# A change to a kernel

A Trainium2 kernel in Tile. Each change is traced through the code before it is run; then its result is given, and at the end why.

## The inputs

From the reference program:

~~~python
D_MODEL = 1024
BATCH = 1
SEQ = 2048
DEPTH = 1
DEC_BATCH = 8
DEC_SEQ = 1
PAST_LEN = 16384
PAGE_SIZE = 128
D_A = D_MODEL
H_A = 4
DH_A = D_A // H_A
CONV_W = 4
D_B = D_MODEL
G_B = 4
DG_B = D_B // G_B
CHUNK = 128
D_PLE = 256
EPS = 1e-6
IN_SPLITS = (2 * D_A, D_A, D_A, D_A, H_A, H_A, D_B, D_B, D_B, D_MODEL, D_MODEL)
N_IN = 5 * D_A + 2 * H_A + 3 * D_B + 2 * D_MODEL
kernel_name = 'hybrid_mlstm_chunkmlp_decode_step'
_drawn_inputs = setup_inputs
def setup_inputs(seed: int = 0) -> dict:
    key = jax.random.key(seed)
    ks = jax.random.split(key, 32)
    def nrm(k, shape, s):
        return jax.random.normal(k, shape, jnp.float32) * s
    b_gates = jnp.concatenate([
        nrm(ks[10], (DEPTH, H_A), 0.1),
        jnp.linspace(3.0, 6.0, H_A, dtype=jnp.float32)[None, :] + nrm(ks[11], (DEPTH, H_A), 0.1)], axis=-1)
    return {
        'x_prompt': nrm(ks[0], (BATCH, SEQ, D_MODEL), 1.0),
        'x_sample': nrm(ks[1], (DEC_BATCH, DEC_SEQ, D_MODEL), 1.0),
        'state_C': nrm(ks[2], (DEPTH, DEC_BATCH, H_A, DH_A, DH_A), DH_A ** -0.5),
        'state_n': nrm(ks[3], (DEPTH, DEC_BATCH, H_A, DH_A), DH_A ** -0.5),
        'state_m': nrm(ks[4], (DEPTH, DEC_BATCH, H_A), 1.0),
        'state_conv': nrm(ks[5], (DEPTH, DEC_BATCH, CONV_W - 1, 2 * D_A), 1.0),
        'p_prompt': nrm(ks[6], (DEPTH, BATCH, SEQ, D_PLE), 1.0),
        'p_sample': nrm(ks[7], (DEPTH, DEC_BATCH, DEC_SEQ, D_PLE), 1.0),
        'g_pre': 1.0 + nrm(ks[8], (DEPTH, D_MODEL), 0.01),
        'w_in': nrm(ks[9], (DEPTH, D_MODEL, N_IN), D_MODEL ** -0.5),
        'b_gates': b_gates,
        'conv_w': nrm(ks[12], (DEPTH, CONV_W, 2 * D_A), CONV_W ** -0.5),
        'conv_b': nrm(ks[13], (DEPTH, 2 * D_A), 0.01),
        'g_head': 1.0 + nrm(ks[14], (DEPTH, D_A), 0.01),
        'g_lnv': 1.0 + nrm(ks[15], (DEPTH, D_B), 0.01),
        'b_lnv': nrm(ks[16], (DEPTH, D_B), 0.01),
        'w_s': nrm(ks[17], (DEPTH, G_B, CHUNK, CHUNK), CHUNK ** -0.5),
        'b_s': 1.0 + nrm(ks[18], (DEPTH, G_B, CHUNK), 0.1),
        'w_pa': nrm(ks[19], (DEPTH, D_A, D_MODEL), D_A ** -0.5),
        'w_pb': nrm(ks[20], (DEPTH, D_B, D_MODEL), D_B ** -0.5),
        'w_out': nrm(ks[21], (DEPTH, D_MODEL, D_MODEL), D_MODEL ** -0.5),
        'g_post': 1.0 + nrm(ks[22], (DEPTH, D_MODEL), 0.01),
        'w_ple': nrm(ks[23], (DEPTH, D_PLE, D_MODEL), D_PLE ** -0.5),
        'w_ple_gate': nrm(ks[24], (DEPTH, D_MODEL, D_MODEL), D_MODEL ** -0.5),
        'g_ple': 1.0 + nrm(ks[25], (DEPTH, D_MODEL), 0.01),
    }
def setup_inputs(seed=0):
    import zlib
    import numpy as np
    out = dict(_drawn_inputs(seed))
    spreads = {}
    factors = {'g_pre': 3.068,
     'g_head': 157.601,
     'g_lnv': 121.122,
     'b_lnv': 114.766,
     'g_post': 132.468,
     'g_ple': 200.0,
     'conv_b': 8.0,
     'b_s': 4.024}
    for name, (base, spread) in spreads.items():
        noise = np.random.default_rng([zlib.crc32(name.encode()), seed]).standard_normal(out[name].shape)
        drawn = base * np.exp(spread * noise) if base else spread * noise
        out[name] = __import__('jax').numpy.asarray(drawn.astype(out[name].dtype))
    for name, factor in factors.items():
        out[name] = (out[name] * factor).astype(out[name].dtype)
    return out
~~~

## The kernel

This version passes the check below. Parts that the changes do not touch are left out, as marked.

~~~python
from contextlib import ExitStack
import concourse.bass as bass
import concourse.tile as tile
from concourse import mybir
from concourse._compat import with_exitstack
from concourse.masks import make_identity
F32 = mybir.dt.float32
F32R = mybir.dt.float32r
AF = mybir.ActivationFunctionType
ALU = mybir.AluOpType
AX = mybir.AxisListType
PSUM = bass.MemoryType.PSUM
P = 128
D = 1024
K = D // P
H = 4
DH = 256
DV = DH + 2
NB = 8
SEQ = 2048
CH = 128
TP = 512
NC = TP // CH
NP = SEQ // TP
NS = 8
TPS = TP + NS
EPS = 1e-6
NEG = -1.0e30
C_Q, C_K, C_V, C_O, C_ZA = 0, 1024, 2048, 3072, 4096
C_IG, C_FG = 5120, 5124
C_U, C_VB, C_ZB, C_GA, C_GB = 5128, 6152, 7176, 8200, 9224
class Src:
    def __init__(self, hi, lo):
        self.hi, self.lo = hi, lo
    def get(self, k, low, a, b):
        return (self.lo if low else self.hi)[k // 2][:, k % 2, a:b]
@with_exitstack
def tile_layer(ctx: ExitStack, tc: tile.TileContext, I, O):
    nc = tc.nc
    V, S, G, T = nc.vector, nc.scalar, nc.gpsimd, nc.tensor
    cp = ctx.enter_context(tc.tile_pool(name="const", bufs=1))
    hp = ctx.enter_context(tc.tile_pool(name="hT", bufs=8))
    pp = ctx.enter_context(tc.tile_pool(name="p4", bufs=24))
    wp = ctx.enter_context(tc.tile_pool(name="w", bufs=3))
    tp = ctx.enter_context(tc.tile_pool(name="t2", bufs=9))
    sp = ctx.enter_context(tc.tile_pool(name="small", bufs=2))
    pa = ctx.enter_context(tc.tile_pool(name="acc", bufs=8, space=PSUM))
    dp = ctx.enter_context(tc.tile_pool(name="scratch", bufs=1, space=bass.MemoryType.DRAM))
    def const(shape, name, dt=F32):
        return cp.tile(shape, dt, tag=name, name=name)
    def piece(shape, dt=F32, name="pc"):
        return pp.tile(shape, dt, tag="p4", name=name)
    def tmp(shape=(P, 524), name="tmp"):
        return tp.tile(list(shape), F32, tag="t2", name=name)
    def acc(shape=(P, 512), name="acc"):
        return pa.tile(list(shape), F32, tag="acc", name=name)
    def smp(shape=(P, 512), name="smp"):
        return pa.tile(list(shape), F32, tag="acc", name=name)
    def small(shape, name):
        return sp.tile(list(shape), F32, tag=name, name=name)
    def once(shape, name):
        return sp.tile(list(shape), F32, tag=name, name=name, bufs=1)
    def load(out, in_):
        nc.sync.dma_start(out=out, in_=in_)
    def store(out, in_):
        nc.sync.dma_start(out=out, in_=in_)
    def copy(out, in_, scale=None):
        if scale is None:
            S.activation(out, in_, AF.Copy)
        else:
            S.activation(out, in_, AF.Copy, scale=scale)
    def sub_hi(eng, lo, full, hi):
        eng.tensor_tensor(lo, full, hi.bitcast(F32), op=ALU.subtract)
    qa, qb, qc = [], [], []
    def advance(q):
        while q:
            try:
                next(q[0])
                return
            except StopIteration:
                q.pop(0)
    def pump():
        advance(qa)
        advance(qb)
        advance(qc)
    def drain(q):
        while q:
            advance(q)
# ... lines 89 to 99 left out
    bg = const([P, 8], "bg")
    wgraw = const([P, K, 8], "wgraw")
    wmT = const([P, H, P], "wmT")
    biasT = const([P, K, P], "biasT")
# ... lines 104 to 108 left out
    svd = dp.tile([NS, D], F32, tag="svd", name="svd")
    mds = [dp.tile([H, TP], F32, tag=f"md{i}", name=f"md{i}") for i in range(2)]
    def consts_vecs():
        vrow = tmp([104, P], "vrow")
        load(vrow[0:8, :], I["g_pre"].rearrange("o (k p) -> (o k) p", p=P))
        load(vrow[8:16, :], I["g_head"].rearrange("o (k p) -> (o k) p", p=P))
        load(vrow[16:24, :], I["g_lnv"].rearrange("o (k p) -> (o k) p", p=P))
        load(vrow[24:40, :], I["conv_b"].rearrange("o (k p) -> (o k) p", p=P))
        load(vrow[40:104, :], I["conv_w"].rearrange("o j (k p) -> (o j k) p", p=P))
        vps = smp()
        T.transpose(vps[:, 0:104], vrow[0:104, :], ident[0:104, 0:104])
        V.tensor_copy(vecs, vps[:, 0:104])
    def consts_a():
        load(bg, I["b_gates"][0].partition_broadcast(P))
        G.memset(ones, 1.0)
        G.memset(zrow, 0.0)
        G.memset(rows, 0.0)
        G.memset(mask, 0.0)
        G.affine_select(out=mask, in_=mask, compare_op=ALU.is_ge, fill=NEG, base=0,
                        pattern=[[1, P]], channel_multiplier=-1)
        G.memset(cext, 0.0)
        G.memset(halo, 0.0)
        G.memset(mcar, 0.0)
    def consts_b():
        wsr = tmp([P, H, P], "wsr")
        load(wsr, I["w_s"][0].rearrange("g t s -> t g s"))
        for g in range(H):
            G.affine_select(out=wsr[:, g, :], in_=wsr[:, g, :], compare_op=ALU.is_ge, fill=0.0, base=0,
                            pattern=[[-1, P]], channel_multiplier=1)
        blv = piece([P, D])
        load(blv, I["b_lnv"][0].partition_broadcast(P))
        bsr = tmp([1, H, P], "bsr")
        load(bsr, I["b_s"][0:1])
        yield
        yield
# ... lines 144 to 152 left out
                T.matmul(bps[:, j, :], blv[:, d * P:(d + 1) * P], wmT[:, d // 2, :], start=True, stop=False)
                T.matmul(bps[:, j, :], ones[0:1, :], bsr[0:1, d // 2, :], start=False, stop=True)
            V.tensor_copy(biasT[:, 4 * jj:4 * jj + 4, :], bps)
            yield
    def pow_rstd(out, ms):
        G.tensor_scalar(out, ms, EPS, None, op0=ALU.add)
        G.tensor_tensor(out, out, mhalf[0:out.shape[0], 0:out.shape[1]], op=ALU.pow)
    def sumsq(x, acc_out, n, scale):
        rws = x.shape[0]
        junk = tmp(name="junk")
        S.activation(junk[0:rws, 0:n], x, AF.Square, scale=scale, accum_out=acc_out)
    low = [G]
    def split_w(raw, shape, eng=None):
        hi = wp.tile([P] + shape, F32R, tag="whi", name="whi", bufs=2)
        lo = wp.tile([P] + shape, F32R, tag="wlo", name="wlo", bufs=2)
        copy(hi, raw)
        sub_hi(eng or low[0], lo, raw, hi)
        return hi, lo
    def wunit(w, k0, nk, c0, nw, extra=None, eng=None):
        ne = 0 if extra is None else 8
        raw = wp.tile([P, nk, nw + ne], F32, tag="wraw", name="wraw")
        load(raw[:, :, 0:nw], w[k0 * P:(k0 + nk) * P, c0:c0 + nw].rearrange("(k p) c -> p k c", p=P))
        if ne:
            G.tensor_copy(raw[:, :, nw:nw + ne], extra[:, k0:k0 + nk, :])
        return split_w(raw, [nk, nw + ne], eng)
    def segs(p):
        return [(0, 256), (256, TPS)] if p == 0 else [(0, TP)]
    def gemm_feat(w, c0, src, p):
        hi, lo = wunit(w, 0, K, c0, P)
        out = [(acc(), a, b) for a, b in segs(p)]
        for k in range(K):
            for wt, low in ((hi, 0), (hi, 1), (lo, 0)):
                for t, a, b in out:
                    T.matmul(t[:, 0:b - a], wt[:, k, :], src.get(k, low, a, b),
                             start=(k == 0 and wt is hi and not low), stop=(k == K - 1 and wt is lo))
        return [(t[:, 0:b - a], a, b) for t, a, b in out]
    def gemm_tok(w, c0, src, slhs, nk=K, extra=None, pre=None):
        n = 256 + (0 if extra is None else 8)
        if extra is None:
            out = [acc([P, 2, 256]) for _ in range(2)]
            tiles = [out[c // 2][:, c % 2, :] for c in range(NC)]
        else:
            out = None
            tiles = [acc([P, n]) for _ in range(NC)]
        so = smp([40, n]) if slhs is not None else None
        step = min(4, nk)
        if pre:
            for c in range(NC):
                for kk in range(nk):
                    hi, lo = pre[kk // step]
                    for xl, wt in ((0, hi), (0, lo), (1, hi)):
                        T.matmul(tiles[c], src.get(kk, xl, c * CH, (c + 1) * CH), wt[:, kk % step, :],
                                 start=(kk == 0 and not xl and wt is hi), stop=(kk == nk - 1 and xl == 1))
        for k0 in range(0, nk, step):
            hi, lo = pre[k0 // step] if pre else wunit(w, k0, step, c0, 256, extra)
            for c in range(NC) if not pre else ():
                for k in range(step):
                    kk = k0 + k
                    for xl, wt in ((0, hi), (0, lo), (1, hi)):
                        T.matmul(tiles[c], src.get(kk, xl, c * CH, (c + 1) * CH), wt[:, k, :],
                                 start=(kk == 0 and not xl and wt is hi and (c % 2 == 0 or out is None)),
                                 stop=(kk == nk - 1 and xl == 1 and (c % 2 == 1 or out is None)))
            if slhs is not None:
                for k in range(step):
                    kk = k0 + k
                    for wt in (hi, lo):
                        T.matmul(so, slhs[:, kk, :], wt[:, k, :],
                                 start=(kk == 0 and wt is hi), stop=(kk == nk - 1 and wt is lo))
            if k0 + step < nk:
                pump()
        return tiles, out, so
    def samp_sum(dst, so, c0=0, n=256):
        t = tmp(name="ssum")
        copy(t[0:NS, 0:n], so[32:40, c0:c0 + n])
        V.tensor_tensor(dst, so[0:NS, c0:c0 + n], t[0:NS, 0:n], op=ALU.add)
    def new_src(pool, tag):
        hi = [pool.tile([P, 2, TPS], F32R, tag=tag, name=f"{tag}h") for _ in range(4)]
        lo = [pool.tile([P, 2, TPS], F32R, tag=tag, name=f"{tag}l") for _ in range(4)]
        return Src(hi, lo)
    def samp_split(src, full, npc=4):
        for j in range(npc):
            hi, lo = src.hi[j][:, :, TP:TPS], src.lo[j][:, :, TP:TPS]
            copy(hi, full[:, 2 * j:2 * j + 2, :])
            sub_hi(V, lo, full[:, 2 * j:2 * j + 2, :], hi)
    def samp_lhs(src, npc=4, tag="slhs"):
        t = sp.tile([P, 2 * npc, 40], F32R, tag=tag, name=tag, bufs=1)
        V.memset(t.bitcast(F32), 0.0)
        for j in range(npc):
            V.tensor_copy(t[:, 2 * j:2 * j + 2, 0:8], src.hi[j][:, :, TP:TPS].bitcast(F32))
            V.tensor_copy(t[:, 2 * j:2 * j + 2, 32:40], src.lo[j][:, :, TP:TPS].bitcast(F32))
        return t
    def samp_T(dst, x, n):
        t = smp([P, n, NS])
        for k in range(n):
            T.transpose(t[:, k, :], x[0:NS, k * P:(k + 1) * P], ident[0:NS, 0:NS])
        V.tensor_copy(dst, t)
    def split_T(dst, t, kk, c):
        for i in range(2):
            j = 2 * kk + i
            hi = dst.hi[j][:, :, c * CH:(c + 1) * CH]
            copy(hi, t[:, 2 * i:2 * i + 2, :])
            sub_hi(V, dst.lo[j][:, :, c * CH:(c + 1) * CH], t[:, 2 * i:2 * i + 2, :], hi)
    def hprep(p, src):
        ss = small([P, NC + 1, 2], "hss")
        ms = small([P, NC + 1], "hms")
        rs = small([P, NC + 1], "hrs")
        gp = None
        for c in range(NC + (1 if p == 0 else 0)):
            n = P if c < NC else NS
            x = piece([P, D], name="x")
            load(x[0:n], I["x_prompt"][0, p * TP + c * CH:p * TP + (c + 1) * CH, :] if c < NC
                 else I["x_sample"][:, 0, :])
            if gp is None:
                gp = piece([P, D], name="gp")
                load(gp, I["g_pre"][0].partition_broadcast(P))
            for i in range(2):
                sumsq(x[0:n, i * 512:(i + 1) * 512], ss[0:n, c, i:i + 1], 512, 1.0 / 32.0)
            V.tensor_tensor(ms[0:n, c:c + 1], ss[0:n, c, 0:1], ss[0:n, c, 1:2], op=ALU.add)
            pow_rstd(rs[0:n, c:c + 1], ms[0:n, c:c + 1])
            V.scalar_tensor_tensor(x[0:n], x[0:n], rs[0:n, c:c + 1], gp[0:n], op0=ALU.mult, op1=ALU.mult)
            yield
            if c < NC:
                for kk in range(2):
                    t = smp([P, 4, P])
                    for k in range(4):
                        T.transpose(t[:, k, :], x[:, (4 * kk + k) * P:(4 * kk + k + 1) * P], ident)
                    split_T(src, t, kk, c)
            else:
                xt = once([P, K, NS], "xst")
                samp_T(xt, x, K)
                samp_split(src, xt)
            yield
    class Gates:
        pass
    def gates(p, tiles, so, gt):
        n = NC + (1 if p == 0 else 0)
        gs = small([P, NC + 1, 8], "gs")
# ... lines 290 to 299 left out
        V.tensor_scalar(z, e, 2.0, None, op0=ALU.add)
        V.reciprocal(z, z)
        V.tensor_tensor(z, z, e, op=ALU.mult)
        V.tensor_tensor(w, z, z, op=ALU.mult)
# ... lines 304 to 306 left out
        V.scalar_tensor_tensor(q, q, 1.0, z, op0=ALU.add, op1=ALU.mult)
        V.tensor_scalar(xf, xf, 0.0, None, op0=ALU.min)
# ... lines 309 to 318 left out
        for c in range(NC):
            sl = slice(c * CH, (c + 1) * CH)
            V.tensor_tensor_scan(fc[:, sl], ones[0:H, :], lfp[:, sl], 0.0, op0=ALU.mult, op1=ALU.add)
        V.tensor_tensor(rows[0:H, :], igp, fc, op=ALU.subtract)
        for c in range(NC):
            sl = slice(c * CH, (c + 1) * CH)
            last = (c + 1) * CH - 1
            V.tensor_tensor_scan(mm[:, sl], zrow, rows[0:H, sl], mc[:, c:c + 1], op0=ALU.add, op1=ALU.max)
            V.tensor_tensor(mc[:, c + 1:c + 2], fc[:, last:last + 1], mm[:, last:last + 1], op=ALU.add)
        V.tensor_copy(mcar, mc[:, NC:NC + 1])
        for c in range(NC):
            sl = slice(c * CH, (c + 1) * CH)
            V.tensor_scalar(rows[32:32 + H, sl], mm[:, sl], -1.0, mc[:, c:c + 1], op0=ALU.mult, op1=ALU.add)
        V.scalar_tensor_tensor(rows[64:64 + H, :], fc, -1.0, mm, op0=ALU.mult, op1=ALU.subtract)
        nm = tmp(name="gn")[0:H, 0:TP]
        V.tensor_scalar(nm, mm, -1.0, None, op0=ALU.mult)
        md = mds[p % 2]
        store(md, nm)
        dt = [piece([P, 2, TP], name="dt") for _ in range(2)]
        for i in range(2):
            load(dt[i], md[2 * i:2 * i + 2, :].partition_broadcast(P))
        gt.d = [dt[h // 2][:, h % 2, :] for h in range(H)]
        if p == 0:
            sm = once([NS, H], "smm")
            load(sm, I["state_m"][0])
            t, mn, ar = once([NS, H], "sgt"), once([NS, H], "smn"), once([NS, 3, H], "sar")
            V.tensor_tensor(t, gs[0:NS, NC, 4:8], sm, op=ALU.add)
# ... lines 346 to 364 left out
        at = small([P, NC, H], "at")
# ... lines 366 to 372 left out
        gt.fst = small([P, H, NC], "fst")
        S.activation(gt.fst, fps, AF.Exp)
        yield
        for h in range(H):
            d = gt.d[h]
            for c in range(NC):
                dc = d[:, c * CH:(c + 1) * CH]
                V.scalar_tensor_tensor(dc, dc, at[:, c, h:h + 1], mask, op0=ALU.add, op1=ALU.add)
            S.activation(d, d, AF.Exp)
            if h % 2:
                yield
    def conv(p, ct, src, dst, kscale):
        out = gemm_feat(I["w_in"][0], ct * P, src, p)
        raw, y, sg = tmp(name="raw"), tmp(name="y"), tmp(name="sg")
        G.tensor_copy(raw[:, 0:3], halo[:, ct, :])
        for t, a, b in out:
            copy(raw[:, 3 + a:3 + b], t)
        V.tensor_scalar(y[:, 0:TP], raw[:, 0:TP], convw[:, 0, ct:ct + 1], convb[:, ct:ct + 1],
                        op0=ALU.mult, op1=ALU.add)
        for j in range(1, 4):
            V.scalar_tensor_tensor(y[:, 0:TP], raw[:, j:j + TP], convw[:, j, ct:ct + 1], y[:, 0:TP],
                                   op0=ALU.mult, op1=ALU.add)
        G.tensor_copy(halo[:, ct, :], raw[:, TP:TP + 3])
        if p == 0:
            G.tensor_copy(sqk[:, ct, :], raw[:, 3 + TP:3 + TPS])
        S.activation(sg[:, 0:TP], y[:, 0:TP], AF.Sigmoid)
        if kscale is None:
            V.tensor_tensor(dst, y[:, 0:TP], sg[:, 0:TP], op=ALU.mult)
        else:
            V.scalar_tensor_tensor(dst, y[:, 0:TP], kscale, sg[:, 0:TP], op0=ALU.mult, op1=ALU.mult)
    def out_gate(p, ct, src, dst):
        so, sz = tmp(name="so"), tmp(name="sz")
        n = TPS if p == 0 else TP
        for t, a, b in gemm_feat(I["w_in"][0], C_O + ct * P, src, p):
            S.activation(so[:, a:b], t, AF.Sigmoid)
        pump()
        for t, a, b in gemm_feat(I["w_in"][0], C_ZA + ct * P, src, p):
            S.activation(sz[:, a:b], t, AF.Sigmoid)
            V.scalar_tensor_tensor(sz[:, a:b], t, ghead[:, ct:ct + 1], sz[:, a:b], op0=ALU.mult, op1=ALU.mult)
        G.tensor_tensor(dst, sz[:, 0:TP], so[:, 0:TP], op=ALU.mult)
        if p == 0:
            V.tensor_tensor(sgate[:, ct, :], sz[:, TP:TPS], so[:, TP:TPS], op=ALU.mult)
        pump()
    def split_to(hi, lo, full, eng):
        copy(hi, full)
        sub_hi(eng, lo, full, hi)
    def attention(h, q, k, g, v, gt, ya):
        vh, vl = v
        def split_c():
            hi = tp.tile([P, 2, DV], F32R, tag="t2", name="ch")
            lo = tp.tile([P, 2, DV], F32R, tag="t2", name="cl")
            split_to(hi, lo, cext[:, h], V)
            return hi, lo
        def mm3(out, terms):
            n = len(terms)
            for i, (a, b) in enumerate(terms):
                T.matmul(out, a, b, start=(i == 0), stop=(i == n - 1))
        sps = smp([P, NC, CH])
        for c in range(NC):
            for kt in range(2):
                sl = slice(c * CH, (c + 1) * CH)
                T.matmul(sps[:, c, :], k[:, kt, sl], q[:, kt, sl], start=(kt == 0), stop=(kt == 1))
        kh, kl = piece([P, NC, DH], F32R, "kwh"), piece([P, NC, DH], F32R, "kwl")
        for cc in range(NC // 2):
            kps = smp([P, 2, DH])
            for c in range(2):
                for kt in range(2):
                    c0 = (2 * cc + c) * CH
                    T.transpose(kps[:, c, kt * P:(kt + 1) * P], k[:, kt, c0:c0 + CH], ident)
            for c in range(2):
                cg = 2 * cc + c
# ... lines 444 to 449 left out
        sh, sl_ = (tp.tile([P, TP], F32R, tag="t2", name=nm) for nm in ("sdh", "sdl"))
        split_to(sh, sl_, sd, V)
        qh, ql = piece([P, 2, TP], F32R, "qh"), piece([P, 2, TP], F32R, "ql")
        split_to(qh, ql, q, V)
        ch, cl = split_c()
        yield
        num = piece([P, NC, DV], name="num")
        ss = small([P, NC], "ass")
        for c in range(NC):
            sl = slice(c * CH, (c + 1) * CH)
            p1 = smp([P, DV])
            mm3(p1, [(sh[:, sl], vh[:, c, :]), (sh[:, sl], vl[:, c, :]), (sl_[:, sl], vh[:, c, :])])
            copy(num[:, c, :], p1)
            cur = ch, cl
# ... lines 464 to 469 left out
            p2 = smp([P, DV])
            mm3(p2, [(x[:, kt, sl], y[:, kt, :]) for x, y in ((qh, cur[0]), (ql, cur[0]), (qh, cur[1]))
                     for kt in range(2)])
            V.scalar_tensor_tensor(num[:, c, :], p2, gt.wt[:, c, h:h + 1], num[:, c, :], op0=ALU.mult, op1=ALU.add)
            sumsq(num[:, c, 0:DH], ss[:, c:c + 1], DH, 1.0 / 16.0)
            if c < NC - 1:
                ch, cl = split_c()
# ... lines 477 to 482 left out
        V.tensor_tensor(u, rc, rc, op=ALU.mult)
        V.tensor_tensor(u, u, ss, op=ALU.mult)
        pow_rstd(ab, u)
        V.tensor_tensor(rc, rc, ab, op=ALU.mult)
# ... lines 487 to 497 left out
    class BranchA:
        pass
    def v_unit(A, h, pre=None):
        p = A.p
        tiles, pairs, so = gemm_tok(I["w_in"][0], C_V + h * DH, A.src, A.slhs, extra=wgraw if h == 0 else None,
# ... lines 503 to 520 left out
    def branch_start(p, src, pre=None):
        A = BranchA()
        A.p, A.src, A.gt, A.v = p, src, Gates(), []
        A.slhs = samp_lhs(src) if p == 0 else None
        v_unit(A, 0, pre)
        return A
    def branch_a(A):
        p, src, gt, vs = A.p, A.src, A.gt, A.v
        ya = Src([], [])
# ... lines 530 to 566 left out
    def sample_conv_state(st):
        store(O["conv_sample"][0, :, 0:2, :], I["state_conv"][0, :, 1:3, :])
        src = I["state_conv"][0].rearrange("b j c -> (b j) c")
# ... lines 570 to 574 left out
        for i in range(4):
# ... lines 576 to 579 left out
            yield
    def sample_head(h, st, gt, ya):
        def half(x):
            return x.rearrange("p (i k) b -> p i k b", i=2)[:, :, 2 * h:2 * h + 2, :]
        hd = slice(h * DH, (h + 1) * DH)
        vb, cs = [], []
        def load_state(i):
            c = piece([P, 2, 2, DH], name="cs")
            for b in range(2):
                load(c[:, b], I["state_C"][0, 2 * i + b, h].rearrange("(t p) v -> p t v", p=P))
            cs.append(c)
            if i % 2 == 0:
                v = piece([P, 4, DH], name="vb")
                load(v, svd[2 * i:2 * i + 4, hd].partition_broadcast(P))
                vb.append(v)
        def update_state(i):
            for b in range(2):
                bb = 2 * i + b
                copy(cs[i][:, b], cs[i][:, b], scale=gt.sb[:, 0, h, bb:bb + 1])
                for kt in range(2):
                    V.scalar_tensor_tensor(cs[i][:, b, kt, :], vb[i // 2][:, bb % 4, :], kd[:, kt, bb:bb + 1],
                                           cs[i][:, b, kt, :], op0=ALU.mult, op1=ALU.add)
                store(O["C_sample"][0, bb, h].rearrange("(t p) v -> p t v", p=P), cs[i][:, b])
# ... lines 603 to 623 left out
        V.tensor_tensor(y, y, t, op=ALU.mult)
# ... lines 625 to 634 left out
        V.tensor_tensor(nn, nn, kd, op=ALU.add)
        V.tensor_tensor(pr, nn, qs, op=ALU.mult)
# ... lines 637 to 649 left out
        ab, rc, ss = small([NS, 1], "sab"), small([NS, 1], "src"), small([NS, 1], "sss")
# ... lines 651 to 657 left out
        for i in range(4):
# ... lines 659 to 662 left out
            for b in range(2):
                bb = 2 * i + b
                for kt in range(2):
                    T.matmul(hps, qm[:, kt, bb, :], cs[i][:, b, kt, :], start=(bb == 0 and kt == 0),
                             stop=(bb == NS - 1 and kt == 1))
            if i < 3:
                yield
        hs = tmp([NS, DH], "hs")
        V.tensor_scalar(hs, hps, rc, None, op0=ALU.mult)
        sumsq(hs, ss, DH, 1.0 / 16.0)
        pow_rstd(ab, ss)
        V.tensor_scalar(hs, hs, ab, None, op0=ALU.mult)
        yield
        yt = small([P, 2, NS], "syt")
        samp_T(yt, hs, 2)
        V.tensor_tensor(yt, yt, sgate[:, 2 * h:2 * h + 2, :], op=ALU.mult)
        hi, lo = ya.hi[h][:, :, TP:TPS], ya.lo[h][:, :, TP:TPS]
        copy(hi, yt)
        sub_hi(V, lo, yt, hi)
        yield
    def b_norm(p, src, slhs):
        xh = [piece([P, NC, 256], name="xh") for _ in range(4)]
        st = small([P, NC + 1, 4, 6], "bst")
        mv = small([P, NC + 1, 2], "bmv")
        rs = small([P, NC + 1], "brs")
        xs = [tmp([NS, 512], "xs") for _ in range(2)] if p == 0 else None
        for u in range(4):
            tiles, pairs, so = gemm_tok(I["w_in"][0], C_VB + u * 256, src, slhs)
            for i in range(2):
                copy(xh[u][:, 2 * i:2 * i + 2, :], pairs[i])
# ... lines 693 to 707 left out
        if p == 0:
            sm = once([P, K, NS], "smix")
            qc.append(sample_b(xs, st, mv, rs, sm))
        return xh, sm
    def sample_b(xs, st, mv, rs, sm):
        V.bn_aggr(mv[0:NS, NC, :], st[0:NS, NC].rearrange("p u s -> p (u s)"))
        pow_rstd(rs[0:NS, NC:NC + 1], mv[0:NS, NC, 1:2])
        w0 = once([P, 2, H], "w0")
        load(w0[:, 0, :], I["w_s"][0, :, 0, 0].partition_broadcast(P))
        load(w0[:, 1, :], I["b_s"][0, :, 0].partition_broadcast(P))
        for i in range(2):
            cs = slice(i * 512, (i + 1) * 512)
            gl, bl = tmp([NS, 512], "gl"), tmp([NS, 512], "bl")
            load(gl, I["g_lnv"][0, cs].partition_broadcast(NS))
            load(bl, I["b_lnv"][0, cs].partition_broadcast(NS))
            x = xs[i]
            V.tensor_scalar(x, x, mv[0:NS, NC, 0:1], rs[0:NS, NC:NC + 1], op0=ALU.subtract, op1=ALU.mult)
            V.tensor_tensor(x, x, gl, op=ALU.mult)
            V.tensor_tensor(x, x, bl, op=ALU.add)
            store(O["chunk_v_sample"][0, :, 0, cs], x)
        yield
        for i in range(2):
            samp_T(sm[:, 4 * i:4 * i + 4, :], xs[i], 4)
        for g in range(H):
            V.tensor_scalar(sm[:, 2 * g:2 * g + 2, :], sm[:, 2 * g:2 * g + 2, :], w0[:, 0, g:g + 1],
                            w0[:, 1, g:g + 1], op0=ALU.mult, op1=ALU.add)
        yield
    def b_gate(p, src, xh, sm, yb):
        w = I["w_in"][0]
        n = TPS if p == 0 else TP
        for j in range(K):
            gb = tmp(name="gb")
            for t, a, b in gemm_feat(w, C_ZB + j * P, src, p):
                S.activation(gb[:, a:b], t, AF.Sigmoid)
                V.tensor_tensor(gb[:, a:b], t, gb[:, a:b], op=ALU.mult)
            pump()
            for t, a, b in gemm_feat(w, C_U + j * P, src, p):
                V.tensor_tensor(gb[:, a:b], t, gb[:, a:b], op=ALU.mult)
            pump()
            mps = smp([P, NC, CH])
            for c in range(NC):
                T.matmul(mps[:, c, :], xh[j // 2][:, c, (j % 2) * P:(j % 2 + 1) * P], wmT[:, j // 2, :],
                         start=True, stop=True)
            y = tmp(name="yb")
            V.scalar_tensor_tensor(y[:, 0:TP].rearrange("p (c t) -> p c t", c=NC), mps, glnv[:, j:j + 1],
                                   biasT[:, j, :].unsqueeze(1).broadcast_to([P, NC, CH]),
                                   op0=ALU.mult, op1=ALU.add)
            if p == 0:
                V.tensor_copy(y[:, TP:TPS], sm[:, j, :])
            G.tensor_tensor(y[:, 0:n], y[:, 0:n], gb[:, 0:n], op=ALU.mult)
            split_to(yb.hi[j // 2][:, j % 2, 0:n], yb.lo[j // 2][:, j % 2, 0:n], y[:, 0:n], V)
    def merge_a(p, src, ya):
        ma = [piece([P, 2, TPS], name="ma") for _ in range(4)]
        for e in range(K):
            sa = tmp(name="sa")
            for t, a, b in gemm_feat(I["w_in"][0], C_GA + e * P, src, p):
                S.activation(sa[:, a:b], t, AF.Sigmoid)
            for t, a, b in gemm_feat(I["w_pa"][0], e * P, ya, p):
                V.tensor_tensor(ma[e // 2][:, e % 2, a:b], t, sa[:, a:b], op=ALU.mult)
            pump()
        return ma
    def merge_b(p, src, yb, ma, mg):
        n = TPS if p == 0 else TP
        for e in range(K):
            sb = tmp(name="sbm")
            for t, a, b in gemm_feat(I["w_in"][0], C_GB + e * P, src, p):
                S.activation(sb[:, a:b], t, AF.Sigmoid)
            for t, a, b in gemm_feat(I["w_pb"][0], e * P, yb, p):
                V.tensor_tensor(sb[:, a:b], t, sb[:, a:b], op=ALU.mult)
            G.tensor_tensor(sb[:, 0:n], sb[:, 0:n], ma[e // 2][:, e % 2, 0:n], op=ALU.add)
            split_to(mg.hi[e // 2][:, e % 2, 0:n], mg.lo[e // 2][:, e % 2, 0:n], sb[:, 0:n], V)
            pump()
    def rms_tail(ss, rs, n):
        ms = small([P, NC + 1], "oms")
        V.tensor_reduce(ms[:, 0:NC], ss[:, 0:NC, :], axis=AX.X, op=ALU.add)
        pow_rstd(rs[:, 0:NC], ms[:, 0:NC])
        if n > NC:
            V.tensor_reduce(ms[0:NS, NC:], ss[0:NS, NC:, :], axis=AX.X, op=ALU.add)
            pow_rstd(rs[0:NS, NC:], ms[0:NS, NC:])
    def tok_norm(w, src, slhs, gam, dst, ss, u, nk=K):
        cs = slice(u * 256, (u + 1) * 256)
        tiles, pairs, so = gemm_tok(w, u * 256, src, slhs, nk)
        for c in range(NC):
            sumsq(tiles[c], ss[:, c, u:u + 1], 256, 1.0 / 32.0)
            V.tensor_tensor(dst[c][:, cs], tiles[c], gam[:, cs], op=ALU.mult)
        if so is not None:
            samp_sum(dst[NC][0:NS, cs], so)
            sumsq(dst[NC][0:NS, cs], ss[0:NS, NC, u:u + 1], 256, 1.0 / 32.0)
            V.tensor_tensor(dst[NC][0:NS, cs], dst[NC][0:NS, cs], gam[0:NS, cs], op=ALU.mult)
    def pprep(p, pt):
        n = NC + (1 if p == 0 else 0)
        pr = []
        for c in range(n):
            m = P if c < NC else NS
            t = tmp([P, 256], "prow")
            load(t[0:m], I["p_prompt"][0, 0, p * TP + c * CH:p * TP + (c + 1) * CH, :] if c < NC
                 else I["p_sample"][0, :, 0, :])
            pr.append(t)
        yield
        for c in range(n):
            if c < NC:
                t = smp([P, 2, P])
                for k in range(2):
                    T.transpose(t[:, k, :], pr[c][:, k * P:(k + 1) * P], ident)
                hi = pt.hi[0][:, :, c * CH:(c + 1) * CH]
                copy(hi, t)
                sub_hi(V, pt.lo[0][:, :, c * CH:(c + 1) * CH], t, hi)
            else:
                f = once([P, 2, NS], "pst")
                samp_T(f, pr[c], 2)
                samp_split(pt, f, 1)
            yield
    def out_phase(p, mg, pt, mid):
        n = NC + (1 if p == 0 else 0)
        ss, rs = small([P, NC + 1, 4], "oss"), small([P, NC + 1], "ors")
        sl = samp_lhs(mg) if p == 0 else None
        x1 = [piece([P, D], name="x1") for _ in range(n)]
        gpost = piece([P, D], name="gpost")
        load(gpost, I["g_post"][0].partition_broadcast(P))
        ss2, rs2 = small([P, NC + 1, 4], "oss2"), small([P, NC + 1], "ors2")
        pg = [piece([P, D], name="pg") for _ in range(n)]
        gple = piece([P, D], name="gple")
        load(gple, I["g_ple"][0].partition_broadcast(P))
        sl2 = samp_lhs(pt, 1, "slhp") if p == 0 else None
        late = p == NP - 1
        for u in range(4):
            tok_norm(I["w_out"][0], mg, sl, gpost, x1, ss, u)
            pump()
            if not late:
                tok_norm(I["w_ple"][0], pt, sl2, gple, pg, ss2, u, 2)
        rms_tail(ss, rs, n)
        for c in range(n):
            m = P if c < NC else NS
            for i in range(2):
                cs = slice(i * 512, (i + 1) * 512)
                xr = tmp([P, 512], "xr")
                load(xr[0:m], I["x_prompt"][0, p * TP + c * CH:p * TP + (c + 1) * CH, cs] if c < NC
                     else I["x_sample"][:, 0, cs])
                V.scalar_tensor_tensor(x1[c][0:m, cs], x1[c][0:m, cs], rs[0:m, c:c + 1], xr[0:m],
                                       op0=ALU.mult, op1=ALU.add)
        if late:
            for u in range(4):
                tok_norm(I["w_ple"][0], pt, sl2, gple, pg, ss2, u, 2)
        rms_tail(ss2, rs2, n)
        drain(qb)
        nxt = mid()
        xt = new_src(pp, "p4")
        for c in range(n):
            if c < NC:
                for kk in range(2):
                    t = smp([P, 4, P])
                    for k in range(4):
                        T.transpose(t[:, k, :], x1[c][:, (4 * kk + k) * P:(4 * kk + k + 1) * P], ident)
                    split_T(xt, t, kk, c)
            else:
                f = once([P, K, NS], "xst")
                samp_T(f, x1[c], K)
                samp_split(xt, f)
        sl3 = samp_lhs(xt) if p == 0 else None
        for u in range(4):
            cs = slice(u * 256, (u + 1) * 256)
            tiles, pairs, so = gemm_tok(I["w_ple_gate"][0], u * 256, xt, sl3)
            for i in range(2):
                sg = tmp([P, 2, 256], "osg")
                S.activation(sg, pairs[i], AF.Sigmoid)
                for j in range(2):
                    c = 2 * i + j
                    V.scalar_tensor_tensor(sg[:, j, :], sg[:, j, :], rs2[:, c:c + 1], pg[c][:, cs],
                                           op0=ALU.mult, op1=ALU.mult)
                    V.tensor_tensor(x1[c][:, cs], x1[c][:, cs], sg[:, j, :], op=ALU.add)
                    if p == NP - 1:
                        store(O["y_prompt"][0, p * TP + c * CH:p * TP + (c + 1) * CH, cs], x1[c][:, cs])
            if so is not None:
                sg = tmp([P, 256], "osg")
                samp_sum(sg[0:NS], so)
                S.activation(sg[0:NS], sg[0:NS], AF.Sigmoid)
                V.scalar_tensor_tensor(sg[0:NS], sg[0:NS], rs2[0:NS, NC:], pg[NC][0:NS, cs],
                                       op0=ALU.mult, op1=ALU.mult)
                V.tensor_tensor(x1[NC][0:NS, cs], x1[NC][0:NS, cs], sg[0:NS], op=ALU.add)
            pump()
        if p < NP - 1:
            for c in range(NC):
                store(O["y_prompt"][0, p * TP + c * CH:p * TP + (c + 1) * CH, :], x1[c])
        if p == 0:
            store(O["y_sample"][:, 0, :], x1[NC][0:NS])
        return nxt
    src = new_src(hp, "hT")
    load(wgraw, I["w_in"][0, :, C_IG:C_IG + 8].rearrange("(k p) c -> p k c", p=P))
    for i, _ in enumerate(hprep(0, src)):
        if i == 0:
            pre = [wunit(I["w_in"][0], k0, 4, C_V, 256, wgraw, V) for k0 in (0, 4)]
        if i == 5:
            consts_a()
            consts_vecs()
    A = branch_start(0, src, pre)
    for p in range(NP):
        low[0] = G
        ya = branch_a(A)
        low[0] = V
        xh, sm = b_norm(p, src, A.slhs)
        yb = new_src(pp, "p4")
        b_gate(p, src, xh, sm, yb)
        drain(qa)
        drain(qb)
        drain(qc)
        if p == NP - 1:
            final_state()
        ma = merge_a(p, src, ya)
        mg = new_src(pp, "p4")
        pt = Src([piece([P, 2, TPS], F32R, "pth")], [piece([P, 2, TPS], F32R, "ptl")])
        qc.append(pprep(p, pt))
        merge_b(p, src, yb, ma, mg)
        drain(qc)
        if p + 1 < NP:
# ... lines 922 to 924 left out
        A = out_phase(p, mg, pt, lambda: branch_start(p + 1, src) if p + 1 < NP else None)
_INS = ["x_prompt", "x_sample", "state_C", "state_n", "state_m", "state_conv", "p_prompt", "p_sample",
        "g_pre", "w_in", "b_gates", "conv_w", "conv_b", "g_head", "g_lnv", "b_lnv", "w_s", "b_s",
        "w_pa", "w_pb", "w_out", "g_post", "w_ple", "w_ple_gate", "g_ple"]
_OUTS = [("y_prompt", (1, SEQ, D)), ("y_sample", (NS, 1, D)), ("C_prompt", (1, 1, H, DH, DH)),
         ("n_prompt", (1, 1, H, DH)), ("m_prompt", (1, 1, H)), ("conv_prompt", (1, 1, 3, 2 * D)),
         ("C_sample", (1, NS, H, DH, DH)), ("n_sample", (1, NS, H, DH)), ("m_sample", (1, NS, H)),
         ("conv_sample", (1, NS, 3, 2 * D)), ("chunk_v_sample", (1, NS, 1, D))]
def kernel(**inputs):
# ... lines 934 to 938 left out
    for name in _INS:
        a = _np.ascontiguousarray(inputs[name])
        arrays[f"in_{name}"] = a
        ins[name] = nc.dram_tensor(f"in_{name}", a.shape, mybir.dt.from_np(a.dtype), kind="ExternalInput").ap()
    for name, shape in _OUTS:
        outs[name] = nc.dram_tensor(f"out_{name}", shape, F32, kind="ExternalOutput").ap()
    with tile.TileContext(nc) as tc:
        tile_layer(tc, ins, outs)
    r = _run(nc, [arrays], core_ids=[0])
    return tuple(r.results[0][f"out_{name}"] for name, _ in _OUTS)
~~~

## The check

Each version is built for the chip and then run in the instruction-level simulator with its race detector on. The run must end, and the outputs must be finite and agree with the reference within bounds. A version can fail by a data race, a semaphore race, a deadlock, NaN or inf, wrong values, a read of memory that it has not written, or a refusal by the build. The simulator fills memory that was never written with NaN and refuses most reads of bytes that still belong to an earlier tile. Tile gives a tile its slot at its first write; tiles of one tag take their slots in the order in which the code first writes them, while other ready work may be reordered; a deadlock over slots is found when the kernel is built.

## Change 1, to the kernel above

~~~diff
--- before.py
+++ after.py
@@ -40,8 +40,8 @@
     V, S, G, T = nc.vector, nc.scalar, nc.gpsimd, nc.tensor
     cp = ctx.enter_context(tc.tile_pool(name="const", bufs=1))
     hp = ctx.enter_context(tc.tile_pool(name="hT", bufs=8))
-    pp = ctx.enter_context(tc.tile_pool(name="p4", bufs=24))
-    wp = ctx.enter_context(tc.tile_pool(name="w", bufs=3))
+    pp = ctx.enter_context(tc.tile_pool(name="p4", bufs=23))
+    wp = ctx.enter_context(tc.tile_pool(name="w", bufs=2))
     tp = ctx.enter_context(tc.tile_pool(name="t2", bufs=9))
     sp = ctx.enter_context(tc.tile_pool(name="small", bufs=2))
     pa = ctx.enter_context(tc.tile_pool(name="acc", bufs=8, space=PSUM))
@@ -162,23 +162,32 @@
         junk = tmp(name="junk")
         S.activation(junk[0:rws, 0:n], x, AF.Square, scale=scale, accum_out=acc_out)
     low = [G]
-    def split_w(raw, shape, eng=None):
-        hi = wp.tile([P] + shape, F32R, tag="whi", name="whi", bufs=2)
-        lo = wp.tile([P] + shape, F32R, tag="wlo", name="wlo", bufs=2)
+    def split_w(raw, eng=None):
+        shape = [P, raw.shape[1], raw.shape[2]]
+        hi = wp.tile(shape, F32R, tag="whi", name="whi")
+        lo = wp.tile(shape, F32R, tag="wlo", name="wlo")
         copy(hi, raw)
         sub_hi(eng or low[0], lo, raw, hi)
         return hi, lo
-    def wunit(w, k0, nk, c0, nw, extra=None, eng=None):
+    def wload(w, nk, c0, extra=None):
         ne = 0 if extra is None else 8
-        raw = wp.tile([P, nk, nw + ne], F32, tag="wraw", name="wraw")
-        load(raw[:, :, 0:nw], w[k0 * P:(k0 + nk) * P, c0:c0 + nw].rearrange("(k p) c -> p k c", p=P))
+        raw = wp.tile([P, nk, 256 + ne], F32, tag="wraw", name="wraw")
+        load(raw[:, :, 0:256], w[0:nk * P, c0:c0 + 256].rearrange("(k p) c -> p k c", p=P))
         if ne:
-            G.tensor_copy(raw[:, :, nw:nw + ne], extra[:, k0:k0 + nk, :])
-        return split_w(raw, [nk, nw + ne], eng)
+            G.tensor_copy(raw[:, :, 256:264], extra)
+        return raw
+    pairs_of = {}
+    def wcol(name, base, ct):
+        if ct % 2 == 0:
+            pairs_of[name, base] = wload(I[name][0], K, base + ct * P)
+            raw = pairs_of[name, base]
+        else:
+            raw = pairs_of.pop((name, base))
+        return split_w(raw[:, :, (ct % 2) * P:(ct % 2 + 1) * P])
     def segs(p):
         return [(0, 256), (256, TPS)] if p == 0 else [(0, TP)]
-    def gemm_feat(w, c0, src, p):
-        hi, lo = wunit(w, 0, K, c0, P)
+    def gemm_feat(name, base, ct, src, p):
+        hi, lo = wcol(name, base, ct)
         out = [(acc(), a, b) for a, b in segs(p)]
         for k in range(K):
             for wt, low in ((hi, 0), (hi, 1), (lo, 0)):
@@ -203,8 +212,9 @@
                     for xl, wt in ((0, hi), (0, lo), (1, hi)):
                         T.matmul(tiles[c], src.get(kk, xl, c * CH, (c + 1) * CH), wt[:, kk % step, :],
                                  start=(kk == 0 and not xl and wt is hi), stop=(kk == nk - 1 and xl == 1))
+        raw = None if pre else wload(w, nk, c0, extra)
         for k0 in range(0, nk, step):
-            hi, lo = pre[k0 // step] if pre else wunit(w, k0, step, c0, 256, extra)
+            hi, lo = pre[k0 // step] if pre else split_w(raw[:, k0:k0 + step, :])
             for c in range(NC) if not pre else ():
                 for k in range(step):
                     kk = k0 + k
@@ -382,7 +392,7 @@
             if h % 2:
                 yield
     def conv(p, ct, src, dst, kscale):
-        out = gemm_feat(I["w_in"][0], ct * P, src, p)
+        out = gemm_feat("w_in", C_Q, ct, src, p)
         raw, y, sg = tmp(name="raw"), tmp(name="y"), tmp(name="sg")
         G.tensor_copy(raw[:, 0:3], halo[:, ct, :])
         for t, a, b in out:
@@ -403,10 +413,10 @@
     def out_gate(p, ct, src, dst):
         so, sz = tmp(name="so"), tmp(name="sz")
         n = TPS if p == 0 else TP
-        for t, a, b in gemm_feat(I["w_in"][0], C_O + ct * P, src, p):
+        for t, a, b in gemm_feat("w_in", C_O, ct, src, p):
             S.activation(so[:, a:b], t, AF.Sigmoid)
         pump()
-        for t, a, b in gemm_feat(I["w_in"][0], C_ZA + ct * P, src, p):
+        for t, a, b in gemm_feat("w_in", C_ZA, ct, src, p):
             S.activation(sz[:, a:b], t, AF.Sigmoid)
             V.scalar_tensor_tensor(sz[:, a:b], t, ghead[:, ct:ct + 1], sz[:, a:b], op0=ALU.mult, op1=ALU.mult)
         G.tensor_tensor(dst, sz[:, 0:TP], so[:, 0:TP], op=ALU.mult)
@@ -733,15 +743,14 @@
                             w0[:, 1, g:g + 1], op0=ALU.mult, op1=ALU.add)
         yield
     def b_gate(p, src, xh, sm, yb):
-        w = I["w_in"][0]
         n = TPS if p == 0 else TP
         for j in range(K):
             gb = tmp(name="gb")
-            for t, a, b in gemm_feat(w, C_ZB + j * P, src, p):
+            for t, a, b in gemm_feat("w_in", C_ZB, j, src, p):
                 S.activation(gb[:, a:b], t, AF.Sigmoid)
                 V.tensor_tensor(gb[:, a:b], t, gb[:, a:b], op=ALU.mult)
             pump()
-            for t, a, b in gemm_feat(w, C_U + j * P, src, p):
+            for t, a, b in gemm_feat("w_in", C_U, j, src, p):
                 V.tensor_tensor(gb[:, a:b], t, gb[:, a:b], op=ALU.mult)
             pump()
             mps = smp([P, NC, CH])
@@ -760,9 +769,9 @@
         ma = [piece([P, 2, TPS], name="ma") for _ in range(4)]
         for e in range(K):
             sa = tmp(name="sa")
-            for t, a, b in gemm_feat(I["w_in"][0], C_GA + e * P, src, p):
+            for t, a, b in gemm_feat("w_in", C_GA, e, src, p):
                 S.activation(sa[:, a:b], t, AF.Sigmoid)
-            for t, a, b in gemm_feat(I["w_pa"][0], e * P, ya, p):
+            for t, a, b in gemm_feat("w_pa", 0, e, ya, p):
                 V.tensor_tensor(ma[e // 2][:, e % 2, a:b], t, sa[:, a:b], op=ALU.mult)
             pump()
         return ma
@@ -770,9 +779,9 @@
         n = TPS if p == 0 else TP
         for e in range(K):
             sb = tmp(name="sbm")
-            for t, a, b in gemm_feat(I["w_in"][0], C_GB + e * P, src, p):
+            for t, a, b in gemm_feat("w_in", C_GB, e, src, p):
                 S.activation(sb[:, a:b], t, AF.Sigmoid)
-            for t, a, b in gemm_feat(I["w_pb"][0], e * P, yb, p):
+            for t, a, b in gemm_feat("w_pb", 0, e, yb, p):
                 V.tensor_tensor(sb[:, a:b], t, sb[:, a:b], op=ALU.mult)
             G.tensor_tensor(sb[:, 0:n], sb[:, 0:n], ma[e // 2][:, e % 2, 0:n], op=ALU.add)
             split_to(mg.hi[e // 2][:, e % 2, 0:n], mg.lo[e // 2][:, e % 2, 0:n], sb[:, 0:n], V)
@@ -895,7 +904,8 @@
     load(wgraw, I["w_in"][0, :, C_IG:C_IG + 8].rearrange("(k p) c -> p k c", p=P))
     for i, _ in enumerate(hprep(0, src)):
         if i == 0:
-            pre = [wunit(I["w_in"][0], k0, 4, C_V, 256, wgraw, V) for k0 in (0, 4)]
+            raw = wload(I["w_in"][0], K, C_V, wgraw)
+            pre = [split_w(raw[:, k0:k0 + 4, :], V) for k0 in (0, 4)]
         if i == 5:
             consts_a()
             consts_vecs()
~~~

### Trace

1. The hunks, in order.
 - Pools: `p4` goes from 24 to 23 slots, pool `w` from a default of 3 to 2. Tag `wraw` used the default.
 - `split_w` takes its shape from `raw`; `whi`/`wlo` now use the pool default, 2.
 - `wload` replaces the load in `wunit`: one `wraw` tile `[P, nk, 256(+8)]`. `wcol` keeps a 256-column tile in `pairs_of` from an even `ct` to the odd one.
 - `gemm_feat` takes `name, base, ct`. `gemm_tok` loads one raw tile and splits slices of it.
 - Callers: `conv` (base C_Q), `out_gate` (C_O, C_ZA), `b_gate` (C_ZB, C_U), `merge_a` (C_GA, `w_pa`), `merge_b` (C_GB, `w_pb`).
 - Prologue: one `wload`, two `split_w` calls.

2. Sizes. Old `wraw` maximum: 4·264·4 = 4224 B, times 3 = 12672. New: 8·264·4 = 8448, times 2 = 16896, growth 4224. The largest `p4` tile is `[P, 2, TPS]` = 2·520·4 = 4160 B, so one slot fewer gives 4160 back. Net growth is 64 B per partition. The total cannot be formed, because constants are in left-out lines. `whi` stays at 4·264·4 = 4224 B, 2 slots.

3. Indices in `wcol`. For `b_gate` j=0: columns C_ZB..C_ZB+256, split 0:128. j=1: the same tile, popped, split 128:256, which is C_ZB+128..+256. j=6 loads base+768..1024, j=7 takes its upper half. Correct. The split has shape `[P, 8, 128]`, and `wt[:, k, :]` reads 128 columns. Closed.

4. Indices in `gemm_tok`. For K=8: `raw[:, 0:4, :]`, then `raw[:, 4:8, :]`, each `[P, 4, 256]` or 264. For `w_ple`, nk=2, step=2: `w[0:256, ...]`, one split. `G.tensor_copy(raw[:, :, 256:264], extra)` copies `wgraw` `[P, 8, 8]` SBUF to SBUF, legal for GpSimd, which may not touch PSUM only. Its source is written by `load(wgraw, ...)` before. In the prologue the two splits fill both `whi` slots, and the `pre` branch of `gemm_tok` reads both. Closed.

5. Can two `wraw` slots lock up? In `b_gate` j=0 holds ZB and U. j=1 loads nothing and reads both. j=2 then waits only for j=1's splits. `merge_a` and `merge_b` have the same pattern. The pumped generators that are printed (`sample_b`, `pprep`, `hprep`) never call `wload`. All pairs are popped before `out_phase`. These places close.

6. `conv` uses one key, `("w_in", 0)`, for all `ct`, and `out_gate` keeps two raw tiles from even to odd. Whether `branch_a` calls `ct` pairs back to back, and whether `v_unit` falls between them, stands in left-out lines of `branch_a`. No finding either way.

7. Is 23 enough for `p4`? The heaviest printed place is `out_phase` at p=0, where n = NC + 1 = 5. Tiles that stay live through the u loop:
 - `mg`: 4 hi + 4 lo = 8, read by `tok_norm(I["w_out"][0], mg, ...)` up to u=3.
 - `pt`: 2, read by the `w_ple` product up to u=3.
 - `gpost` 1 and `gple` 1, both read up to u=3.
 - `x1`: 5, first written at u=0, read to the end.
 - `pg`: 5, first written at u=0 because `late` is false, read in the gate loop.
 Sum: 22.

8. What does `pump()` add? `drain(qb)` followed by `nxt = mid()`, that is `branch_start(p + 1, src)`, needs the next tokens in `src`. The printed writer of prompt tokens into `src` is `hprep`. The lines that queue it (922 to 924) are left out, but `drain(qb)` right before `mid()` shows that its steps run in this phase. `hprep` at p=1 adds `gp`, loaded with the first `x` and read for every c: 23. It also adds one `x` per chunk: 24. That equals the old `bufs=24` exactly.

9. First trips by hand, if `hprep` starts with the phase. Loads of `gpost` and `gple`: 8+2+2 = 12. u=0: the pump inside `gemm_tok` (after k0=0) writes `x` and `gp`: 14. `x1[0..4]`: 19. The pump after `tok_norm` runs the transposes of `x`, which frees it: 18. `pg[0..4]`: 23. u=1: the inner pump issues `load(x[0:n], ...)` for c=1 and needs a 24th slot. None is free.

10. Could the load merely wait until u=3 frees `mg`? Work independent of `x` may be reordered, so this needs testing against the other tags. The generator's second step does `t = smp([P, 4, P])`, tag `acc`, first written by `T.transpose(t[:, k, :], x[...], ident)`. The `acc` tiles of `w_ple` u=1 and of `w_out` u=2 and u=3 come later in code order, and tiles of one tag are first written in that order. So `w_out` u=3 cannot start its accumulators before the transposes of `x`. Those need the load of `x`, which needs a slot that only the last reads of `mg`, `pt`, `gpost` or `gple` at u=3 free. `gp` is freed only by the last `hprep` chunk, and `x1` and `pg` later still. The tag `t2` has the same knot: the `junk` in `sumsq` of `x` precedes the `junk` of `tok_norm` u=1.

11. Does another timing of the generator avoid it? If it were one step ahead, `x` of c=1 would be loaded in the outer pump of u=0, before `pg`. Then `pg[4]` is the 24th tile. Its write is independent of `x`, so the load's transposes could free `x` first if their own slots allow. But in `hprep` the second step follows only at the u=1 inner pump, whose `acc` tiles come after those of `w_ple` u=0. One of those tiles is held until `pg[4]` is written: the sample product's `so` is read by `samp_sum` into `pg[NC]`. The 8 `acc` slots leave some room there, so this variant is less certain than step 10. Yet a later chunk still meets 23 held tiles plus its own `x` while u=3 is pending. An `hprep` finished before `out_phase` would leave 22, and then `drain(qb)` would have nothing to do.

12. Later passes: at p=1 and p=2 n is 4, so `x1` and `pg` take 8 and the peak is 22. At p=3 `pg` comes late and no `hprep` runs. After `mid()`, `xt` 8 + `x1` 5 + `pg` 5 = 18. These fit.

13. Weighing. The new weight indices and the pair lifetimes close where printed; the `branch_a` order is open, and 64 B of growth is a small space risk. The firm finding is the `p4` count at p=0: 24 tiles live at once against 23 slots, with the only releases behind `acc` tiles ordered after the blocked one. The forecast is a slot deadlock, found at the build.

Verdict before the run: it deadlocks (chance of passing: 7 in 100).

### Result

The version deadlocked.

~~~text
DeadlockException: Deadlock detected!
Tile slhs_9259 (needed by I-9260, InstMemset from kernel.py::249) is waiting for a slot of tag 'slhs' (without tag= or offset=, a tile's tag is its name) of pool 'small' (bufs=1); all of that tag's slots are held by slhs_8028.
Tile x_8354 (needed by I-8355, InstDMACopy from kernel.py::64) is waiting for a slot of tag 'p4' of pool 'p4' (bufs=23); all of that tag's slots are held by gp_8128, gple_8052, gpost_8043, p4h_7027, p4h_7028, p4h_7029, p4h_7030, p4l_7031, p4l_7032, p4l_7033, p4l_7034, pg_8047, pg_8048, pg_8049, pg_8050, pg_8051, pth_7035, ptl_7036, x1_8038, x1_8039, x1_8040, x1_8041, x1_8042.
Tile wraw_8744 (needed by I-8745, InstDMACopy from kernel.py::64) is waiting for a slot of tag 'wraw' (without tag= or offset=, a tile's tag is its name) of pool 'w' (bufs=2); all of that tag's slots are held by wraw_8518, wraw_8689.
Tile whi_8590 (needed by I-8592, InstActivation from kernel.py::69) is waiting for a slot of tag 'whi' (without tag= or offset=, a tile's tag is its name) of pool 'w' (bufs=2); all of that tag's slots are held by whi_8465, whi_8520.
If the tiles on a line above must be live at the same time, raise bufs= for their tag or give some of them another tag.
  line 955, in kernel: with tile.TileContext(nc) as tc:
~~~

## Trying a fix

Steps 7 to 10 hold: the `p4` line's 23 holders are step 8's sum of `mg`, `pt`, `gpost`, `gple`, five `x1`, five `pg` and `gp`; `x_8354` is the 24th. A repair must keep `pg` unwritten until `mg` is released, within the space bought by `bufs=23`.

~~~diff
--- before.py
+++ after.py
@@ -839,5 +839,5 @@
         load(gple, I["g_ple"][0].partition_broadcast(P))
         sl2 = samp_lhs(pt, 1, "slhp") if p == 0 else None
-        late = p == NP - 1
+        late = p in (0, NP - 1)
         for u in range(4):
             tok_norm(I["w_out"][0], mg, sl, gpost, x1, ss, u)
~~~

At p=0 the `w_out` loop now holds `mg` 8, `pt` 2, `gpost`, `gple`, `x1` 5, `gp` and one `x`: 19. The five `pg` come after `mg` is free, and the gate phase holds 18 plus what `mid()` and its pumps write. Passes 1 and 2 peak at 22. `ss2` is still filled before its `rms_tail`. The pools keep their sizes. The risk left is an overlap of next-pass pieces in left-out lines with `xt`, `x1` and `pg`. Chance of passing: 75 in 100.

The patched version passed the check.

The run confirms that all passes fit in 23 slots; the patched version was not run on a chip. It cures the fault by moving the `w_ple` products of p=0 behind the `w_out` loop, and gives up their interleaving there. The cause's "A repair must keep `pg` unwritten" is too strong: by the printed count one fewer held `p4` tile, such as `gple` under another tag, would be enough, if SBUF has room for that tag. Passes 1 and 2 still interleave, with one slot spare by the printed count.

## Why change 1 failed

The rule is that the tiles of one tag that are live at once may not exceed `bufs`, unless a release can come before the blocked write. It follows from the message and from the check's statement that first writes within a tag keep the code's order. Before the change, `bufs=24` covered the fullest phase with no slot to spare. The waits on the other tags are likely consequences.

On a chip. The build stops while the instructions are being ordered, so no program exists and nothing reaches a chip.

The trace in hindsight. The forecast of a slot deadlock at the build was right. Steps 7 to 10 decided it and hold; step 10 supplies why waiting does not help.
Step 8 inferred that `hprep` runs in this phase from `drain(qb)`, since the queueing lines are left out; the message confirms it. Step 11 is a hypothetical about another timing, not run. The 18 in step 12 counts no tile of the partly left-out `v_unit`, so "These fit" was not fully shown there.
The patched version keeps the paired weight loads and the changed pool sizes. Its pass settles the doubts about the `branch_a` order and the 64 B of growth for the check. No second fault was named.

To carry over. When a change takes a slot from a shared tag, count the tiles live at once in the fullest phase, with those of generators pumped inside it, and check whether the reads that would free a slot stand behind tiles of another tag ordered after the blocked one.
